# Gated-delta and spatial-gating mixer block followed by a top-2 expert layer

A Trainium2 kernel in Tile, and a series of changes to it. Each change is traced through the code, then its result is given.

The kernel runs a mixer on 512 tokens of width 1024, adds the scaled residual, normalizes each row, and routes every token to two of 16 experts. Most products use operands split into a high and a low part, which TensorE multiplies as three matmuls into PSUM. Buffers are placed by hand in one slab at fixed KB offsets per partition, so many names share the same bytes over time; `GR_RAW` and `GR_HI` list the slots for raw and split expert weights. Tile orders accesses to overlapping bytes as the code writes them, and `K` and `issue_after` add further order. The inputs of experts 1 to 15 are gathered by Pool from `hD` into five `XG` buffers, and a `tc.If` block handles experts with more than 128 tokens.

## The inputs

The reference program's inputs, by name, type and shape:

~~~text
x: float32 [1, 512, 1024]
w_in: float32 [1, 1024, 8208]
conv_w: float32 [1, 4, 3072]
a_log: float32 [1, 8]
dt_bias: float32 [1, 8]
dn_norm_g: float32 [1, 128]
w_dn_out: float32 [1, 1024, 1024]
sgu_ln_g: float32 [1, 1024]
sgu_ln_b: float32 [1, 1024]
spatial_w: float32 [1, 8, 128, 128]
spatial_b: float32 [1, 8, 128]
w_sgu_out: float32 [1, 1024, 1024]
w_out: float32 [1, 1024, 1024]
ln1_g: float32 [1, 1024]
ln1_b: float32 [1, 1024]
router_group_w: float32 [1, 1024, 4]
router_group_b: float32 [1, 4]
router_expert_w: float32 [1, 1024, 16]
router_expert_b: float32 [1, 16]
expert_w_gate: float32 [1, 16, 1024, 256]
expert_w_up: float32 [1, 16, 1024, 256]
expert_w_down: float32 [1, 16, 256, 1024]
ln2_g: float32 [1, 1024]
ln2_b: float32 [1, 1024]
~~~

## The kernel

This version passes the check below. Parts that the changes do not touch are left out, as marked.

~~~python
import math
from collections import deque
from contextlib import ExitStack
import numpy as np
import concourse.bass as bass
import concourse.tile as tile
from concourse import mybir
from concourse._compat import with_exitstack
F32 = mybir.dt.float32
F32R = mybir.dt.float32r
F16 = mybir.dt.float16
BF16 = mybir.dt.bfloat16
I32 = mybir.dt.int32
AF = mybir.ActivationFunctionType
ALU = mybir.AluOpType
AX = mybir.AxisListType
D = 1024
S = 512
NT = 4
H = 8
KT = 8
NE = 16
FF = 256
ALPHA = 2.0 ** 0.25
LN_EPS = 1e-5
NORM_EPS = 1e-6
NEG = -1e30
CAP = 128
NBLK = S // CAP
COLS = {"q": 0, "k": 1024, "v": 2048, "z": 3072, "ab": 4096, "u": 4112, "vs": 5136, "gdn": 6160, "gsgu": 7184}
@with_exitstack
def body(ctx: ExitStack, tc: tile.TileContext, P: dict, out):
    nc = tc.nc
    V, A, G, T, SP = nc.vector, nc.scalar, nc.gpsimd, nc.tensor, nc.sync
    psA = ctx.enter_context(tc.tile_pool(name="psA", bufs=4, space=bass.MemoryType.PSUM))
    psB = ctx.enter_context(tc.tile_pool(name="psB", bufs=4, space=bass.MemoryType.PSUM))
    dram = ctx.enter_context(tc.tile_pool(name="dram", bufs=1, space=bass.MemoryType.DRAM))
    AKB = 196
    CKB = 11.75
    n_all = int((AKB + CKB) * 256)
    first = nc.sbuf_base
    slab = nc.alloc_sbuf_tensor("slab", [128, n_all], F32)
    base = -(-first // 32) * 32
    uid = [0]
    def place(off, n, dt, parts=128):
        uid[0] += 1
        return nc.alloc_sbuf_tensor_at(f"r{uid[0]}", [parts, n], dt, offset=base + off * 4).ap()
    def shaped(ap, shape):
        names = "abcd"[:len(shape)]
        if len(shape) == 1:
            return ap
        return ap.rearrange(f"p ({' '.join(names)}) -> p {' '.join(names)}", **{n: v for n, v in zip(names[1:], shape[1:])})
    def reg(kb, *shape, dt=F32):
        n = int(np.prod(shape))
        o = int(round(kb * 256))
        assert o + n <= n_all, (kb, shape)
        return shaped(place(o, n, dt), shape)
    def regr(kb, *shape):
        return reg(kb, *shape, dt=F32R)
    def both(kb, *shape):
        return reg(kb, *shape), regr(kb, *shape)
    f_ = lambda ap: ap.bitcast(F32)
    def pa():
        t = psA.tile([128, 512], F32, name="pa")
        return t
    def pb():
        t = psB.tile([128, 512], F32, name="pb")
        return t
    def v3(ap, b=128):
        return ap.rearrange("p (a b) -> p a b", b=b)
    coff = [AKB * 256]
    def carve(off, shape, dt, parts=128):
        half = dt in (F16, BF16)
        n = int(np.prod(shape))
        w = (n + 1) // 2 if half else n
        assert off + w <= n_all, (off, shape)
        return shaped(place(off, n, dt, parts), shape), off + -(-w // 8) * 8
    def cst(*shape, dt=F32, parts=128):
        ap, coff[0] = carve(coff[0], shape, dt, parts)
        return ap
    def temps(kb, limit_kb):
        o = [int(kb * 256)]
        def get(*shape, dt=F32, parts=128):
            ap, o[0] = carve(o[0], shape, dt, parts)
            assert o[0] <= limit_kb * 256, (kb, o)
            return ap
        return get
# ... lines 88 to 92 left out
    def bcast(src_ap, n):
        return bass.AP(tensor=src_ap.tensor, offset=src_ap.offset, ap=[[0, 128], [1, n]])
    def brow(al, src_ap, n):
        t = al(n)
        SP.dma_start(t, bcast(src_ap, n))
        return t
    XR = reg(104, NT, D)
    XHI = regr(0, KT, S)
    XLO = regr(16, KT, S)
    x_in = P["x"][0].rearrange("(i p) d -> p i d", p=128)
    def xload(n):
        SP.dma_start(XR[:, :, n * 256:n * 256 + 256], x_in[:, :, n * 256:n * 256 + 256])
    xload(0)
    w_in = P["w_in"][0]
    K = tc.keep_in_program_order
    WRAW = [32, 40, 48]
    WHI = [56, 64]
    wcnt = [0]
    def split(raw, lo, hi, eng=V, pin=lambda ins: ins):
        pin(A.activation(hi, raw, AF.Copy))
        pin(eng.tensor_tensor(lo, raw, f_(hi), ALU.subtract))
# ... lines 114 to 127 left out
    class Pieces:
        def __init__(self, aps):
            self.aps, self.kn = aps, aps[0].shape[1]
        def __getitem__(self, ix):
            p, k, c = ix
            return self.aps[k // self.kn][p, k % self.kn, c]
    def wload(src, fetched=None, pin=lambda ins: ins):
        parts, i = fetched or wfetch(src)
        kn, n = parts[0][0].shape[1:]
        his = [regr(WHI[i % 2] + m * 8 / len(parts), kn, n) for m in range(len(parts))]
        for (raw, lo), hi in zip(parts, his):
            split(raw, lo, hi, V, pin)
        return Pieces(his), Pieces([lo for _, lo in parts])
    def wcol(name, cch):
        return w_in[:, COLS[name] + cch * 256:COLS[name] + (cch + 1) * 256]
    def whalf(src, cg, kh):
        return src[kh * 512:kh * 512 + 512, cg * 512:cg * 512 + 512]
# ... lines 145 to 156 left out
    for o, nm in ((0, "conv_w"), (96, "sgu_ln_g"), (104, "sgu_ln_b"), (112, "ln1_g"), (120, "ln1_b")):
        v = P[nm][0]
        v = v.rearrange("j (n c) -> (j n) c", c=128) if nm == "conv_w" else v.rearrange("(n c) -> n c", c=128)
        SP.dma_start(rows[o:o + v.shape[0]], v)
    mixer_only = coff[0]
# ... lines 162 to 167 left out
    def warm(n):
        p = pb()
        for _ in range(n):
            K(T.matmul(p[:, 0:128], ones, ones, start=True, stop=True))
    def xturn(k):
        p = pb()
        for i in range(NT):
            K(T.transpose(p[:, i * 128:(i + 1) * 128], XR[:, i, k * 128:(k + 1) * 128], ident))
        K(A.activation(XHI[:, k, :], p, AF.Copy))
        K(V.tensor_tensor(XLO[:, k, :], p, f_(XHI[:, k, :]), ALU.subtract))
    def mm3(o, lh, ll, rh, rl, first, last, pin=lambda ins: ins):
        pin(T.matmul(o, lh, rh, start=first, stop=False))
        pin(T.matmul(o, lh, rl, start=False, stop=False))
        pin(T.matmul(o, ll, rh, start=False, stop=last))
    def chan_tile(w, j, rh=None, rl=None, pin=lambda ins: ins):
        whi, wlo = w
        p = pa()
        for k in range(KT):
            mm3(p, whi[:, k, j * 128:(j + 1) * 128], wlo[:, k, j * 128:(j + 1) * 128],
                XHI[:, k, :] if rh is None else rh(k), XLO[:, k, :] if rl is None else rl(k),
                k == 0, k == KT - 1, pin)
        return p
    def tok_half(p, w, i, kh, lh=None, ll=None, cs=slice(0, 512), pin=lambda ins: ins, ks=range(4)):
        whi, wlo = w
        ts = slice(i * 128, (i + 1) * 128)
        for k in ks:
            mm3(p, (XHI if lh is None else lh)[:, kh * 4 + k, ts], (XLO if ll is None else ll)[:, kh * 4 + k, ts],
                whi[:, k, cs], wlo[:, k, cs], kh + k == 0, kh == 1 and k == 3, pin)
    def tok_group(src, cg, use):
# ... lines 197 to 205 left out
    Z = reg(168, NT, D)
    def z_use(cg, pin=lambda ins: ins):
        return lambda i, p: pin(A.activation(Z[:, i, cg * 512:(cg + 1) * 512], p, AF.Silu))
    warm(8)
    pz = [pa() for _ in range(NT)]
    def z_first(w, kh, m):
        for i in range(NT):
            tok_half(pz[i], w, i, kh, pin=K, ks=range(2 * m, 2 * m + 2))
# ... lines 214 to 228 left out
    HC = (H, NT)
# ... lines 230 to 288 left out
    gcd = dram.tile([32, 128], F32, name="gcd")
    SP.dma_start(gcd, gcT)
    QK = reg(136, NT, H, 128)
    DM = QK
    KTr = reg(72, H, S)
    QTr = reg(88, H, S)
    VT = reg(104, NT, H, 128)
    AT = reg(120, NT, H, 128)
    XM = reg(152, NT, H, 128)
    YM = AT
    CONV = [192, 194]
    ccnt = [0]
    def scratch(*shape):
        ccnt[0] += 1
        return reg(CONV[ccnt[0] % 2], *shape)
    def conv_silu(p, n, dst):
        acc = scratch(S)
        wc = lambda j: colT[:, j * 24 + n:j * 24 + n + 1]
        A.activation(acc, p, AF.Copy, scale=wc(3))
        for s in (1, 2, 3):
            V.scalar_tensor_tensor(acc[:, s:], p[:, :S - s], wc(3 - s), acc[:, s:], op0=ALU.mult, op1=ALU.add)
        return A.activation(dst, acc, AF.Silu)
# ... lines 311 to 316 left out
    def a_matrix(h):
        p = pkk[h]
        for c in range(NT):
            V.scalar_tensor_tensor(AT[:, c, h], p[:, c * 128:(c + 1) * 128], fk[:, h, c:c + 1], DM[:, c, h],
                                   op0=ALU.mult, op1=ALU.mult)
# ... lines 322 to 324 left out
    for h in range(H):
        if h % 2 == 0:
            w = wload(wcol("k", h // 2)) if h else w_k0
        p = chan_tile(w, h % 2)
        silu = conv_silu(p, 8 + h, KTr[:, h])
# ... lines 330 to 339 left out
        if h == 1:
            for c in range(NT):
                with tc.issue_after(silu.ins):
                    G.affine_select(out=DM[:, c], in_=DM[:, c], compare_op=ALU.is_ge, fill=NEG, base=0,
                                    pattern=[[0, 8], [1, 128]], channel_multiplier=-1)
# ... lines 345 to 351 left out
    PRD = reg(160, 256)
    XD = reg(184, 32, 32)
    XDT = reg(188, 32, 32)
    dA = dram.tile([4, 32, 32, 32], F32, name="dA")
    dX = dram.tile([4, 32, 32, 32], F32, name="dX")
    dY = dram.tile([4, 32, 32, 32], F32, name="dY")
# ... lines 358 to 410 left out
    def block_q(c, hs):
# ... lines 412 to 415 left out
        if hs.start:
            V.tensor_copy(xm[:, :, 0:96], v3(p[:, 0:384], 96))
            G.memset(YM[:, c], 0.0)
            if c % 2 == 1:
                us = slice((c - 1) * H, (c + 1) * H)
                for j in range(4):
                    ps_ = slice(32 * j, 32 * j + 32)
                    SP.dma_start(YMu[ps_, us, ps_], dY[j, us].rearrange("u s t -> s u t"))
        else:
            A.activation(xm[:, :, 0:96], v3(p[:, 0:384], 96), AF.Copy)
    def block_level(n, c, hs):
# ... lines 427 to 433 left out
        elif hs.start:
            A.activation(ym[:n], pv, AF.Copy, scale=-1.0)
        else:
            V.tensor_scalar(ym[:n], pv, -1.0, None, op0=ALU.mult)
    fv = deque([wfetch(wcol("v", 0)), wfetch(wcol("v", 1))])
# ... lines 439 to 462 left out
    SS = reg(184, H, 128)
    QS = reg(188, H, 128)
    KD = reg(192, H, 128)
    B128 = lambda ap: ap[:, :, None].to_broadcast([128, 4, 128])
    for c in range(NT):
# ... lines 468 to 475 left out
        for hh in range(2):
# ... lines 477 to 495 left out
            if c < NT - 1:
# ... lines 497 to 499 left out
                if c == 0:
                    V.tensor_copy(SS[:, hs], v3(p))
                else:
                    for u in range(4):
                        h = hh * 4 + u
# ... lines 505 to 509 left out
            if c > 0:
                V.tensor_tensor(QK[:, c, hs], v3(p), QS[:, hs], ALU.add)
            else:
                A.activation(QK[:, c, hs], v3(p), AF.Copy)
    UG = [both(152 + 2 * gi, S) for gi in range(8)]
# ... lines 515 to 519 left out
    def rsqrt(y, t, a):
        n = t.shape[1]
        yi, ti = y.bitcast(I32), t.bitcast(I32)
        V.tensor_scalar(yi, ti, 1, None, op0=ALU.logical_shift_right)
        V.tensor_tensor(yi, magic.to_broadcast([128, n]), yi, ALU.subtract)
        for _ in range(3):
            V.tensor_tensor(a, y, y, ALU.mult)
            V.scalar_tensor_tensor(a, a, -0.5, t, op0=ALU.mult, op1=ALU.mult)
            V.scalar_tensor_tensor(y, a, 1.5, y, op0=ALU.add, op1=ALU.mult)
    OHI = regr(72, NT, H, 128)
    OLO = regr(88, NT, H, 128)
# ... lines 531 to 547 left out
    VS = reg(104, NT, D)
# ... lines 549 to 551 left out
    WSR = reg(120, 8, 128)
    WST = reg(124, 8, 128)
    EG = reg(128, 8, 128)
# ... lines 555 to 572 left out
    def ln_part(ap, i, n, parts):
        w = D // parts
        V.bn_stats(st[:, i, n], ap[:, n * w:(n + 1) * w])
    def rstd_steps(c):
        yi = rst.bitcast(I32)
        V.tensor_scalar(yi[:, c], lnt.bitcast(I32)[:, c], 1, None, op0=ALU.logical_shift_right)
        V.tensor_tensor(yi[:, c], magic, yi[:, c], ALU.subtract)
        V.tensor_scalar(lnt[:, c], lnt[:, c], -0.5, None, op0=ALU.mult)
        for _ in range(3):
            V.tensor_scalar(lna[:, c], rst[:, c], rst[:, c], lnt[:, c], op0=ALU.mult, op1=ALU.mult)
            V.tensor_scalar(rst[:, c], lna[:, c], 1.5, rst[:, c], op0=ALU.add, op1=ALU.mult)
    def ln_stats(i, parts):
        V.bn_aggr(mv[:, i], st[:, i, 0:parts])
        c = slice(i, i + 1)
        V.tensor_scalar(lnt[:, c], mv[:, i, 1:2], LN_EPS, None, op0=ALU.add)
        rstd_steps(c)
        V.scalar_tensor_tensor(nmr[:, c], mv[:, i, 0:1], -1.0, rst[:, c], op0=ALU.mult, op1=ALU.mult)
    for i in range(NT):
        ln_part(VS[:, i], i, 0, 2)
        ln_part(VS[:, i], i, 1, 2)
        ln_stats(i, 2)
        V.tensor_scalar(VS[:, i], VS[:, i], rst[:, i:i + 1], nmr[:, i:i + 1], op0=ALU.mult, op1=ALU.add)
    GHI = regr(136, 8, S)
    SG = [reg(188, 4, 128), reg(190, 4, 128)]
    SIG = [reg(184, S), reg(186, S)]
    w1 = wload(wcol("gdn", 0))
    first_gates, done = [], []
    for j in range(2):
        first_gates.append(chan_tile(w1, j, pin=lambda ins: done.append(ins) or ins))
        A.activation(SIG[j], first_gates[j], AF.Sigmoid)
    for gi in range(8):
        p = pb()
        with tc.issue_after(done[23].ins):
            for i in range(NT):
                T.matmul(p[:, i * 128:(i + 1) * 128], VS[:, i, gi * 128:(gi + 1) * 128], WST[:, gi], start=True,
                         stop=True)
        s_ = SG[gi % 2]
        V.scalar_tensor_tensor(s_, v3(p), colT[:, 96 + gi:97 + gi], EG[:, gi, None, :].to_broadcast([128, 4, 128]),
                               op0=ALU.mult, op1=ALU.add)
        u_, gl_ = UG[gi]
        G.tensor_tensor(u_, u_, s_.rearrange("p a b -> p (a b)"), ALU.mult)
        A.activation(GHI[:, gi], u_, AF.Copy)
        V.tensor_tensor(gl_, u_, f_(GHI[:, gi]), ALU.subtract)
    YHI = regr(104, 8, S)
    YLO = regr(168, 8, S)
    YT = [reg(188, S), reg(190, S)]
    HT = reg(120, NT, D)
    for i in range(NT):
        SP.dma_start(HT[:, i, :], x_in[:, i, :])
    for cch in range(4):
        cols = slice(cch * 256, (cch + 1) * 256)
        if cch:
            w1 = wload(wcol("gdn", cch))
            for j in range(2):
                p = chan_tile(w1, j)
                A.activation(SIG[j], p, AF.Sigmoid)
        w2 = wload(P["w_dn_out"][0][:, cols])
        for j in range(2):
            p = chan_tile(w2, j, lambda k: OHI[:, :, k], lambda k: OLO[:, :, k])
            V.tensor_tensor(YT[j], p, SIG[j], ALU.mult)
        w3 = wload(wcol("gsgu", cch))
        for j in range(2):
            p = chan_tile(w3, j)
            A.activation(SIG[j], p, AF.Sigmoid)
        w4 = wload(P["w_sgu_out"][0][:, cols])
        for j in range(2):
            n = cch * 2 + j
            p = chan_tile(w4, j, lambda k: GHI[:, k], lambda k: UG[k][1])
            V.tensor_tensor(SIG[j], p, SIG[j], ALU.mult)
            G.tensor_tensor(YT[j], YT[j], SIG[j], ALU.add)
            A.activation(YHI[:, n], YT[j], AF.Copy)
            V.tensor_tensor(YLO[:, n], YT[j], f_(YHI[:, n]), ALU.subtract)
    GR_RAW = [0, 8, 16, 24, 72, 80, 88, 96, 136, 144, 152, 104, 112, 64, 176, 160]
    GR_HI = [56, 32, 40, 48]
    order = []
    for e in range(NE + 1):
        if e < NE:
            order += [(e, 0), (e, 1)]
        if e > 0:
            order.append((e - 1, 2))
    raws, ready = {}, {}
    free, at, nload, last_load = deque(GR_RAW), {}, [0], [None]
    def eload():
        n = nload[0]
        if n >= len(order):
            return
        nload[0] += 1
        e, part = order[n]
        kb = at[n] = free.popleft()
        if part < 2:
            raw, lo = both(kb, 4, 512)
            ks = slice(part * 512, part * 512 + 512)
            SP.dma_start(raw[:, :, 0:FF], P["expert_w_gate"][0][e][ks].rearrange("(k p) f -> p k f", p=128))
            SP.dma_start(raw[:, :, FF:512], P["expert_w_up"][0][e][ks].rearrange("(k p) f -> p k f", p=128))
        else:
            raw, lo = both(kb, 2, D)
            last_load[0] = SP.dma_start(raw, P["expert_w_down"][0][e].rearrange("(k p) d -> p k d", p=128))
        raws[order[n]] = raw, lo
    def esplit(n, later=False):
        if n >= len(order):
            return
        e, part = order[n]
        raw, lo = raws[order[n]]
        kb = GR_HI[n % len(GR_HI)] if n else GR_RAW[-1]
        hi = regr(kb, 4, 512) if part < 2 else regr(kb, 2, D)
        ready[order[n]] = hi, lo
        halves = (slice(0, 2), slice(2, 4)) if part < 2 else (slice(0, 1), slice(1, 2))
        for s in halves:
            K(A.activation(hi[:, s], raw[:, s], AF.Copy))
        def rest():
            for s in halves:
                K(V.tensor_tensor(lo[:, s], raw[:, s], f_(hi[:, s]), ALU.subtract))
        if later:
            return rest
        rest()
    LNR = reg(184, 2, D)
    def ln_rows(gname, bname, dst):
        SP.dma_start(dst[:, 0], bcast(P[gname][0], D))
        SP.dma_start(dst[:, 1], bcast(P[bname][0], D))
    ln_rows("ln1_g", "ln1_b", LNR)
    wr = reg(192, KT, 20)
    SP.dma_start(wr[:, :, 0:4], P["router_group_w"][0].rearrange("(k p) n -> p k n", p=128))
    SP.dma_start(wr[:, :, 4:20], P["router_expert_w"][0].rearrange("(k p) n -> p k n", p=128))
    late = temps(early[0] / 256, early[1] / 256)
    rb = late(20)
    SP.dma_start(rb[:, 0:4], bcast(P["router_group_b"][0], 4))
# ... lines 699 to 712 left out
    def out_half(cg, i, kh, cs=slice(0, 512)):
        if kh == 0:
            po[cg, i] = pa()
        p = po[cg, i][:, 0:cs.stop - cs.start]
        tok_half(p, wq[cg, kh], i, kh, YHI, YLO, cs, *([K] if cg else []))
        if kh == 1:
            hc = HT[:, i, cg * 512 + cs.start:cg * 512 + cs.stop]
            V.scalar_tensor_tensor(hc, hc, ALPHA, p, op0=ALU.mult, op1=ALU.add)
            V.bn_stats(st[:, i, cg + (cs.start > 0)], hc)
# ... lines 722 to 729 left out
    hD = dram.tile([S, D], F32, name="hD")
# ... lines 731 to 733 left out
    rt = temps(48, 52)
    jp2 = rt(128, dt=I32)
    G.iota(jp2, pattern=[[1, 128]], base=0, channel_multiplier=-1)
    upper_s = late(128, dt=BF16)
    V.tensor_scalar(upper_s, jp2, 0.0, None, op0=ALU.is_gt)
    ones_b = late(128, dt=BF16)
    V.memset(ones_b, 1.0)
    iof, irb, pid = late(16), late(128, dt=BF16), late(1)
    G.iota(iof, pattern=[[1, 16]], base=0, channel_multiplier=0, allow_small_or_imprecise_dtypes=True)
    G.iota(irb, pattern=[[1, 128]], base=0, channel_multiplier=0, allow_small_or_imprecise_dtypes=True)
    G.iota(pid, pattern=[[0, 1]], base=0, channel_multiplier=1, allow_small_or_imprecise_dtypes=True)
    below, places = late(4, 4), late(2, 4)
    G.iota(below, pattern=[[1, 4], [-1, 4]], base=0, channel_multiplier=0, allow_small_or_imprecise_dtypes=True)
    V.tensor_scalar(below, below, 0.0, None, op0=ALU.is_gt)
    G.iota(places, pattern=[[1, 2], [1, 4]], base=-3, channel_multiplier=0, allow_small_or_imprecise_dtypes=True)
    eps1 = late(1)
    G.memset(eps1, LN_EPS)
    lns = late(NT)
    A.activation(lns[:, 0:1], eps1, AF.Sqrt)
    PT = [reg(192 + n, 2, 128) for n in range(4)]
    RO = reg(54, NT, 2, 128, dt=BF16)
    EO, EA, rk2 = cst(NT, 2, 16), cst(NT, 16, dt=BF16), cst(NT, 2)
    TE = late(NT, 2, 2, 16, dt=BF16)
    OH0 = reg(52, NT, 128)
    cmp, ra, rb_, oh2, s16 = rt(5, 4, 4), rt(5, 4), rt(5, 4), rt(2, 5, 4), rt(16)
    def normalize(i, w):
        a, b = HT[:, i, 0:w], HT[:, i, w:D]
        A.activation(b, b, AF.Identity, scale=rst[:, i:i + 1], bias=nmr[:, i:i + 1])
        G.tensor_tensor(b, b, LNR[:, 0, w:D], ALU.mult)
        G.tensor_tensor(b, b, LNR[:, 1, w:D], ALU.add)
        V.scalar_tensor_tensor(a, a, rst[:, i:i + 1], LNR[:, 1, 0:w], op0=ALU.mult, op1=ALU.add)
    ptc, plg, ptl = [0], [], {}
    def transposes(i, cch):
        p = pb()
        for u in range(2):
            k = cch * 2 + u
            K(T.transpose(p[:, u * 128:(u + 1) * 128], HT[:, i, k * 128:(k + 1) * 128], ident))
        ptl[i, cch] = PT[ptc[0] % 4]
        ptc[0] += 1
        A.activation(ptl[i, cch], v3(p[:, 0:256]), AF.Copy)
    def logits_part(i, cch):
        if not plg:
            plg.append(pa())
        lp = plg[0][32 * i:32 * i + 20, 0:128]
        for u in range(2):
            k = cch * 2 + u
            K(T.matmul(lp, wrg[:, k, :], ptl[i, cch][:, u], start=k == 0, stop=k == KT - 1))
        if cch == 3:
            A.activation(lgT, lp, AF.Copy)
    def rank_one_hot(ro, rk, i):
        for n in range(2):
            V.tensor_scalar(ro[:, i, n], irb, rk[:, i, n:n + 1], None, op0=ALU.is_equal)
    def finish(i):
        w = 384 if i < NT - 2 else D
        plt[i] = pb()
        K(T.transpose(plt[i][:, :20], lgT, ident[:20, :20]))
        c = slice(i, i + 1)
        V.bn_aggr(mv[:, i], st[:, i, 0:2 + (i == NT - 1)])
        A.activation(lns[:, c], mv[:, i, 1:2], AF.Sqrt, bias=eps1)
        V.tensor_scalar(lnt[:, c], mv[:, i, 1:2], -0.5, -0.5 * LN_EPS, op0=ALU.mult, op1=ALU.add)
        a, b = HT[:, i, 0:w], HT[:, i, w:D]
        V.scalar_tensor_tensor(a, a, mv[:, i, 0:1], LNR[:, 0, 0:w], op0=ALU.subtract, op1=ALU.mult)
        V.reciprocal(rst[:, c], lns[:, c])
        V.tensor_scalar(lna[:, c], rst[:, c], rst[:, c], lnt[:, c], op0=ALU.mult, op1=ALU.mult)
        V.tensor_scalar(rst[:, c], lna[:, c], 1.5, rst[:, c], op0=ALU.add, op1=ALU.mult)
        V.scalar_tensor_tensor(nmr[:, c], mv[:, i, 0:1], -1.0, rst[:, c], op0=ALU.mult, op1=ALU.mult)
        if w < D:
            A.activation(b, b, AF.Identity, scale=rst[:, i:i + 1], bias=nmr[:, i:i + 1])
            G.tensor_tensor(b, b, LNR[:, 0, w:D], ALU.mult)
            G.tensor_tensor(b, b, LNR[:, 1, w:D], ALU.add)
        V.scalar_tensor_tensor(a, a, rst[:, i:i + 1], LNR[:, 1, 0:w], op0=ALU.mult, op1=ALU.add)
        stored[i] = SP.dma_start(hD[i * 128:(i + 1) * 128], HT[:, i])
    def choose(i):
        V.scalar_tensor_tensor(lgb, gsb[:, 0], nmr[:, i:i + 1], gsb[:, 1], op0=ALU.mult, op1=ALU.add)
        V.scalar_tensor_tensor(lg[:, i], plt[i][:, :20], rst[:, i:i + 1], lgb, op0=ALU.mult, op1=ALU.add)
        gj = lambda ap: ap.rearrange("p (g j) -> p g j", j=4)
        lj = gj(lg[:, i])
        full = [128, 5, 4, 4]
        V.tensor_tensor(cmp, lj[:, :, None, :].to_broadcast(full), lj[:, :, :, None].to_broadcast(full), ALU.is_ge)
        V.tensor_tensor(cmp, cmp, below[:, None].to_broadcast(full), ALU.mult)
        V.tensor_reduce(ra, cmp, axis=AX.X, op=ALU.add)
        V.tensor_reduce(rb_, cmp.rearrange("p g j k -> p g k j"), axis=AX.X, op=ALU.add)
        V.tensor_tensor(ra, ra, rb_, ALU.subtract)
        V.tensor_tensor(oh2, ra[:, None].to_broadcast([128, 2, 5, 4]),
                        places[:, :, None].to_broadcast([128, 2, 5, 4]), ALU.is_le)
        goh = oh2[:, 0, 0, :, None].to_broadcast([128, 4, 4])
        V.tensor_tensor(gj(EA[:, i]), oh2[:, 1, 1:5], goh, ALU.mult)
        V.tensor_tensor(gj(EO[:, i, 0]), oh2[:, 0, 1:5], goh, ALU.mult)
        V.tensor_tensor(EO[:, i, 1], EA[:, i], EO[:, i, 0], ALU.subtract)
    def ranks(i):
        p = pb()
        for m in range(i + 1):
            K(T.matmul(p[:, 0:16], upper_s if m == i else ones_b, EA[:, m], start=m == 0, stop=m == i))
        for n in range(2):
            V.scalar_tensor_tensor(s16, EO[:, i, n], 1.0, p[:, 0:16], op0=ALU.mult, op1=ALU.mult,
                                   accum_out=rk2[:, i, n:n + 1])
        rank_one_hot(RO, rk2, i)
        V.tensor_scalar(OH0[:, i], RO[:, i, 0], EO[:, i, 0, 0:1], None, op0=ALU.mult)
        V.scalar_tensor_tensor(OH0[:, i], RO[:, i, 1], EO[:, i, 1, 0:1], OH0[:, i], op0=ALU.mult, op1=ALU.add)
        V.tensor_scalar(TE[:, i, :, 0], EO[:, i], float(128 * i), None, op0=ALU.mult)
        V.tensor_scalar(TE[:, i, :, 1], EO[:, i], pid, None, op0=ALU.mult)
    p0 = []
    def dispatch(i):
        for n in range(2):
            if i == 0:
                p0.append(pa())
            K(T.matmul(p0[n], OH0[:, i], HT[:, i, n * 512:(n + 1) * 512], start=i == 0, stop=i == NT - 1))
    stored, plt = {}, {}
    for step in """c0a t00 t10 t01 c0b l00 l10 l01 t11 t20 t30 c1a l11 l20 l30 t02 t03 t21 t31 c1b l02 l03 l21 l31 c2a f0 s0 g0
# ... lines 843 to 847 left out
        elif kind == "e":
            out_half(1, NT - 1, int(step[2] == "b"), slice(v[0] * 256, v[0] * 256 + 256))
        else:
            {"t": transposes, "l": logits_part, "f": finish, "g": choose, "r": ranks, "d": dispatch, "s": esplit}[kind](*v)
    eload()
    with tc.issue_after(stored[NT - 1].ins):
        eload()
    nxt = [2]
    def splits(n=1):
        for _ in range(n):
            esplit(nxt[0])
            nxt[0] += 1
    NL = 12
# ... lines 861 to 863 left out
    XG = [reg(o, D) for o in (184, 188, 192, 0, 4)]
    K(A.activation(XG[0][:, 0:512], p0[0], AF.Copy))
    K(A.activation(XG[0][:, 512:D], p0[1], AF.Copy))
    def rank_tokens(dst, ro):
        p = pb()
        for i in range(NT):
            for n in range(2):
                for m in range(2):
                    K(T.matmul(p[:, 0:16], ro[:, i, n], TE[:, i, n, m], start=i + n + m == 0,
                               stop=i == NT - 1 and n + m == 2))
        V.tensor_copy(dst, p[:, 0:16])
    XGH, XGL = regr(168, KT, 128), regr(172, KT, 128)
    FHH = cst(2, 128, dt=F32R)
    FHL = carve(mixer_only, (2, 128), F32R)[0]
    ZROW = NL * CAP
    yD = dram.tile([ZROW + 1, D], F32, name="yD")
    Y_LAST, yo = [], {}
    E0 = 3
    def store(e):
        SP.dma_start(yD[e * CAP:(e + 1) * CAP], yo[e])
    OHT = [regr(o, S) for o in (188, 190, 192, 194)]
    def turn(e, hh):
        if e >= NE:
            return
        p = pb()
        for u in range(4):
            k = hh * 4 + u
            K(T.transpose(p[:, u * 128:(u + 1) * 128], XG[e % 5][:, k * 128:(k + 1) * 128], ident))
        hs = slice(hh * 4, hh * 4 + 4)
        K(A.activation(XGH[:, hs], v3(p), AF.Copy))
        K(V.tensor_tensor(XGL[:, hs], v3(p), f_(XGH[:, hs]), ALU.subtract))
    pgu = {}
    used, owed, kept = [0], [0], deque()
    def release():
        n = used[0]
        used[0] += 1
        if n == 0:
            eload()
            return
        if owed[0]:
            owed[0] -= 1
            kept.extend((at[n], at[n] + 4))
        else:
            free.append(at[n])
            eload()
    def kmm3(*args):
        K(T.matmul(args[0], args[1], args[3], start=args[5], stop=False))
        K(T.matmul(args[0], args[1], args[4], start=False, stop=False))
        K(T.matmul(args[0], args[2], args[3], start=False, stop=args[6]))
    def gate_up(e, part):
        if e >= NE:
            return
        if part == 0:
            pgu[e] = pa()
        wh, wl = ready[(e, part)]
        for k in range(4):
            kk = part * 4 + k
            kmm3(pgu[e], XGH[:, kk], XGL[:, kk], wh[:, k], wl[:, k], kk == 0, kk == KT - 1)
        release()
    def down(e, n):
# ... lines 924 to 939 left out
        if n == 0:
            yo[e] = reg(kept.popleft(), D) if e >= E0 else XG[(e + 2) % 5]
        K(A.activation(yo[e][:, ns], p, AF.Copy, scale=w_))
        if n == 1 and e < E0:
            store(e)
    def swiglu(e):
        if e < NE:
            K(A.activation(SGB, pgu[e][:, 0:FF], AF.Silu))
            K(V.tensor_tensor(SGB, SGB, pgu[e][:, FF:512], ALU.mult))
    acc = {}
    def rows_of_last(i, n, ms, pool=pb):
        if ms[0] == 0:
            acc[i, n] = pool()
        for m in ms:
            for y in Y_LAST[m]:
                K(T.matmul(acc[i, n], OHT[m][:, i * 128:(i + 1) * 128], y[:, n * 512:(n + 1) * 512],
                           start=m == 0 and y is Y_LAST[m][0], stop=m == NE - NL - 1 and y is Y_LAST[m][1]))
# ... lines 957 to 963 left out
    rks = V.tensor_copy(cmi, cmx)
    def gather(e):
        if e < NE:
            return G.indirect_dma_start(out=XG[e % 5], out_offset=None, in_=hD,
                                        in_offset=bass.IndirectOffsetOnAxis(ap=idx[:, e:e + 1], axis=0))
    second = gather(1)
    eload()
    eload()
    turn(0, 0)
    turn(0, 1)
    esplit(1)
    gate_up(0, 0)
    gt = cst(NT, 2)
    ge, pg, gm = rt(NT, 4), rt(NT), rt(NT)
    ml, e2, t1, eid, s32 = rt(NT, 2), rt(NT), rt(NT), cst(NT, 2), rt(NT, 2, 16)
    with tc.issue_after(rks.ins):
        V.tensor_reduce(gm, lg[:, :, 0:4], axis=AX.X, op=ALU.max)
        V.tensor_tensor(ge, lg[:, :, 0:4], gm[:, :, None].to_broadcast([128, NT, 4]), ALU.subtract)
# ... lines 982 to 993 left out
    yO = dram.tile([(NBLK - 1) * NE * CAP, D], F32, name="yO")
    iD = dram.tile([(NBLK - 1) * NE, CAP, 1], I32, name="iD")
    with tc.issue_after(second.ins):
        most = nc.values_load(cmi[0:1, 0:1], min_val=0, max_val=S,
                              skip_runtime_bounds_check_because="a count of tokens")
    gto = cst(NT, 2)
    with tc.If(most > CAP):
        OW, OX, OXT, OY = reg(40, 2048), reg(192, D), reg(48, KT, 128), reg(192, D)
        OS, OFT = reg(52, FF), reg(53, FF)
        ORO = reg(48, NT, 2, 128, dt=BF16)
        oidx, ork, oi = cst(16, dt=I32), cst(NT, 2), cst(1, dt=I32)
        V.tensor_scalar(gto, rk2, float(CAP), None, op0=ALU.is_ge)
        V.tensor_tensor(gto, gt, gto, ALU.mult)
        V.tensor_copy(ork, rk2)
        with tc.For_i(0, NBLK - 1, 1) as bo:
            V.tensor_scalar(ork, ork, float(CAP), None, op0=ALU.subtract)
            for i in range(NT):
                rank_one_hot(ORO, ork, i)
            rank_tokens(oidx, ORO)
            SP.dma_start(iD[bass.ds(bo * NE, NE)].rearrange("e p o -> p (e o)"), oidx)
        with tc.For_i(0, NE, 1) as eo:
            wex = lambda nm, r: P[nm][0][bass.ds(eo, 1)].rearrange("o (k p) f -> p (o k) f", p=128)[:, r]
            with tc.For_i(0, NBLK - 1, 1) as bo:
                SP.dma_start(oi, iD[bass.ds(bo * NE + eo, 1)].rearrange("b p o -> p (b o)"))
                G.indirect_dma_start(out=OX, out_offset=None, in_=hD,
                                     in_offset=bass.IndirectOffsetOnAxis(ap=oi[:, 0:1], axis=0))
                for hh in range(2):
                    p = pb()
                    for u in range(4):
                        k = hh * 4 + u
                        T.transpose(p[:, u * 128:(u + 1) * 128], OX[:, k * 128:(k + 1) * 128], ident)
                    V.tensor_copy(OXT[:, hh * 4:hh * 4 + 4], v3(p))
                p = pa()
                OGU = OW.rearrange("p (k f) -> p k f", f=512)
                for hh in range(2):
                    ks = slice(hh * 4, hh * 4 + 4)
                    SP.dma_start(OGU[:, :, 0:FF], wex("expert_w_gate", ks))
                    SP.dma_start(OGU[:, :, FF:512], wex("expert_w_up", ks))
                    for k in range(4):
                        T.matmul(p, OXT[:, hh * 4 + k], OGU[:, k], start=hh + k == 0, stop=hh * 4 + k == KT - 1)
                A.activation(OS, p[:, 0:FF], AF.Silu)
                V.tensor_tensor(OS, OS, p[:, FF:512], ALU.mult)
                p = pb()
                for f in range(2):
                    T.transpose(p[:, f * 128:(f + 1) * 128], OS[:, f * 128:(f + 1) * 128], ident)
                V.tensor_copy(OFT, p[:, 0:256])
                OD = OW.rearrange("p (k d) -> p k d", d=D)
                SP.dma_start(OD, wex("expert_w_down", slice(0, 2)))
                for n in range(2):
                    p = pa()
                    ns = slice(n * 512, (n + 1) * 512)
                    for f in range(2):
                        T.matmul(p, OFT[:, f * 128:(f + 1) * 128], OD[:, f, ns], start=f == 0, stop=f == 1)
                    V.tensor_copy(OY[:, ns], p)
                SP.dma_start(yO[bass.ds(eo * ((NBLK - 1) * CAP) + bo * CAP, CAP)], OY)
        osl, oslf = cst(NT, 2, dt=I32), cst(NT, 2)
        V.tensor_scalar(oslf, rk2, float(-CAP), 0.0, op0=ALU.add, op1=ALU.max)
        V.scalar_tensor_tensor(oslf, eid, float((NBLK - 1) * CAP), oslf, op0=ALU.mult, op1=ALU.add)
        V.tensor_copy(osl, oslf)
        for i in range(NT):
            for n in range(2):
                G.indirect_dma_start(out=OX, out_offset=None, in_=yO,
                                     in_offset=bass.IndirectOffsetOnAxis(ap=osl[:, i, n:n + 1], axis=0))
                V.scalar_tensor_tensor(HT[:, i], OX, gto[:, i, n:n + 1], HT[:, i], op0=ALU.mult, op1=ALU.add)
    A.activation(gto[:, 0, 0:1], ones[:, 0:1], AF.Silu)
    SGB = cst(FF)
    behind = V.memset(gto[:, 0, 1:2], 0.0)
    with tc.issue_after(behind.ins):
        K(V.memset(SGB[0:4], 0.0))
        GE, GB = cst(NT, 2, 16), cst(NT, 2, 3, 16, dt=BF16)
        V.tensor_tensor(GE, EO, gt[:, :, :, None].to_broadcast([128, NT, 2, 16]), ALU.mult)
        for n in range(3):
            V.tensor_copy(GB[:, :, :, n], GE)
            if n < 2:
                V.tensor_tensor(GE, GE, GB[:, :, :, n], ALU.subtract)
        slf, ovr = cst(NT, 2), cst(NT, 2)
        V.tensor_scalar(ovr, rk2, float(CAP), None, op0=ALU.is_ge)
        V.scalar_tensor_tensor(slf, eid, float(CAP), rk2, op0=ALU.mult, op1=ALU.add)
        V.scalar_tensor_tensor(slf, ovr, float(ZROW), slf, op0=ALU.mult, op1=ALU.add)
        V.tensor_scalar(sli, slf, float(ZROW), None, op0=ALU.min)
        rs4 = cst(NT, NE - NL, 2)
        V.tensor_tensor(rs4.rearrange("p i e n -> p i n e"), EO[:, :, :, NL:NE],
                        rk2[:, :, :, None].to_broadcast([128, NT, 2, NE - NL]), ALU.mult)
        V.tensor_reduce(rkv, rs4, axis=AX.X, op=ALU.add)
        V.scalar_tensor_tensor(rkv, EA[:, :, NL:NE], -1.0, rkv, op0=ALU.add, op1=ALU.add)
    EPS2 = LN_EPS / ALPHA ** 2
    eps2 = cst(1)
    G.memset(eps2, EPS2)
    gather(2)
    K(SP.dma_start(yD[ZROW:ZROW + 1].rearrange("o (a b) -> (o a) b", b=FF), SGB[0:4]))
    splits()
    gate_up(0, 1)
    gather(3)
    gather(4)
    p = pb()
    for i in range(NT):
        for n in range(2):
            T.matmul(p[:, 0:48], RO[:, i, n], GB[:, i, n].rearrange("p a b -> p (a b)"),
                     start=i + n == 0, stop=i == NT - 1 and n == 1)
    V.tensor_copy(gsl, p[:, 0:16])
    V.tensor_tensor(gsl, gsl, p[:, 16:32], ALU.add)
    V.tensor_tensor(gsl, gsl, p[:, 32:48], ALU.add)
    turn(1, 0)
    splits()
    turn(1, 1)
    swiglu(0)
    splits()
    rkD = dram.tile([(NE - NL) * NT, 128], BF16, name="rkD")
    p = pb()
    T.transpose(p[:(NE - NL) * NT, :128], rke.rearrange("p e i -> p (e i)"), ident)
    rkT = cst(128, parts=(NE - NL) * NT, dt=BF16)
    A.activation(rkT, p[:(NE - NL) * NT, :128], AF.Copy)
    SP.dma_start(rkD, rkT)
    for e in range(NE):
        if E0 <= e < NL and (e == E0 or not (e - E0) % 2 == 0):
            owed[0] += 1
        gate_up(e + 1, 0)
        if e == NE - 2:
            LNR2 = reg(free.pop(), 2, D)
            ln_rows("ln2_g", "ln2_b", LNR2)
        if e < NE - 2:
            splits()
        p = pb()
        for f in range(2):
            K(T.transpose(p[:, f * 128:(f + 1) * 128], SGB[:, f * 128:(f + 1) * 128], ident))
        K(A.activation(FHH, v3(p[:, 0:256]), AF.Copy))
        K(V.tensor_tensor(FHL, v3(p[:, 0:256]), f_(FHH), ALU.subtract))
        turn(e + 2, 0)
        if e == NE - 1:
            for n in range(2):
                K(V.tensor_tensor(HT[:, 0], HT[:, 0], YG[0][n], ALU.add))
            rows_of_last(1, 0, (0, 1))
        gate_up(e + 1, 1)
        splits()
        turn(e + 2, 1)
        if e <= E0:
            gather(e + 5)
        if e == E0:
            gather(e + 6)
        if e >= E0:
            gather(e + 7)
        if e == E0:
            kept_rk = kept.popleft()
            OHR = reg(kept_rk, NE - NL, NT, 128, dt=BF16)
            SP.dma_start(OHR, bass.AP(tensor=rkD.tensor, offset=rkD.offset,
                                      ap=[[0, 128], [NT * 128, NE - NL], [128, NT], [1, 128]]))
        swiglu(e + 1)
        splits()
        down(e, 0)
        down(e, 1)
        if e == NE - 2:
            rows_of_last(0, 0, (0, 1))
            rows_of_last(0, 1, (0, 1))
        if NL - 2 <= e < NE - 2:
            m = e - NL + 2
            K(V.tensor_scalar(OHT[m], OHR[:, m].rearrange("p i t -> p (i t)"), pid, None, op0=ALU.is_equal))
        if e == NL:
            with tc.issue_after(last_load[0].ins):
                for m in range(E0, NL):
                    store(m)
        if e == NE - 3:
            YG = [yo[m] for m in range(E0, NL)] + [reg(kept_rk, D)]
# ... lines 1156 to 1158 left out
            YG = [YG[i * 2:i * 2 + 2] for i in range(NT)]
# ... lines 1160 to 1170 left out
    JUNK, HA = reg(56, D), reg(32, NT, D)
    def total(i):
        for n in range(2):
            h_ = HT[:, i, n * 512:(n + 1) * 512]
            K(V.scalar_tensor_tensor(h_, acc[i, n], 1.0, h_, op0=ALU.mult, op1=ALU.add, accum_out=lsm[:, i, n:n + 1]))
        K(V.tensor_scalar(lnm[:, i:i + 1], lsm[:, i, 0:1], lsm[:, i, 1:2], -1.0 / D, op0=ALU.add, op1=ALU.mult))
        K(A.activation(JUNK, HT[:, i], AF.Square, bias=lnm[:, i:i + 1], accum_out=lss[:, i:i + 1]))
        K(A.activation(lsd[:, i:i + 1], lss[:, i:i + 1], AF.Sqrt, scale=1.0 / D, bias=eps2))
    def inv_std(i):
        c = slice(i, i + 1)
        K(V.tensor_scalar(lnt[:, c], lss[:, c], -0.5 / D, -0.5 * EPS2, op0=ALU.mult, op1=ALU.add))
        K(V.reciprocal(rst[:, c], lsd[:, c]))
        K(V.tensor_scalar(lna[:, c], rst[:, c], rst[:, c], lnt[:, c], op0=ALU.mult, op1=ALU.mult))
        K(V.tensor_scalar(rst[:, c], lna[:, c], 1.5, rst[:, c], op0=ALU.add, op1=ALU.mult))
        K(V.tensor_tensor(nmr[:, c], lnm[:, c], rst[:, c], ALU.mult))
    def half1(i, w):
        K(V.scalar_tensor_tensor(HA[:, i, 0:w], HT[:, i, 0:w], lnm[:, i:i + 1], LNR2[:, 0, 0:w], op0=ALU.add, op1=ALU.mult))
    def half2(i, w):
        a, b = HA[:, i, 0:w], HT[:, i, w:D]
        K(A.activation(b, b, AF.Identity, scale=rst[:, i:i + 1], bias=nmr[:, i:i + 1]))
        K(V.scalar_tensor_tensor(a, a, rst[:, i:i + 1], LNR2[:, 1, 0:w], op0=ALU.mult, op1=ALU.add))
        K(G.tensor_tensor(b, b, LNR2[:, 0, w:D], ALU.mult))
        K(G.tensor_tensor(b, b, LNR2[:, 1, w:D], ALU.add))
        SP.dma_start(out_v[:, i, 0:w], a)
        SP.dma_start(out_v[:, i, w:D], b)
# ... lines 1196 to 1199 left out
    ALL = tuple(range(NE - NL))
# ... lines 1201 to 1213 left out
_INS = ["x", "w_in", "conv_w", "a_log", "dt_bias", "dn_norm_g", "w_dn_out", "sgu_ln_g", "sgu_ln_b", "spatial_w",
        "spatial_b", "w_sgu_out", "w_out", "ln1_g", "ln1_b", "router_group_w", "router_group_b", "router_expert_w",
        "router_expert_b", "expert_w_gate", "expert_w_up", "expert_w_down", "ln2_g", "ln2_b"]
def kernel(**inputs):
# ... lines 1218 to 1221 left out
    for name in _INS:
        a = np.ascontiguousarray(inputs[name])
        arrays[f"in_{name}_dram"] = a
        params[name] = nc.dram_tensor(f"in_{name}_dram", a.shape, mybir.dt.from_np(a.dtype), kind="ExternalInput").ap()
    out = nc.dram_tensor("out_0_dram", (1, S, D), F32, kind="ExternalOutput").ap()
    with tile.TileContext(nc) as tc:
        body(tc, params, out)
    r = run_bass_kernel_spmd(nc, [arrays], core_ids=[0])
    return r.results[0]["out_0_dram"]
~~~

## The check

Each version is built for the chip and then run in the instruction-level simulator with its race detector on. The run must end, and the outputs must be finite and agree with the reference within bounds. A version can fail by a data race (a PSUM bank conflict among them), a semaphore race, a deadlock, NaN or inf, wrong values, a read of memory that it has not written, or a refusal by the build. The simulator fills memory that was never written with NaN and refuses most reads of bytes that still belong to an earlier tile. Tile gives a tile its slot at its first write; tiles of one tag take their slots in the order in which the code first writes them, while other ready work may be reordered; a deadlock over slots is found when the kernel is built.

## Change 1, to the kernel above

~~~diff
--- before.py
+++ after.py
@@ -642,7 +642,7 @@
             G.tensor_tensor(YT[j], YT[j], SIG[j], ALU.add)
             A.activation(YHI[:, n], YT[j], AF.Copy)
             V.tensor_tensor(YLO[:, n], YT[j], f_(YHI[:, n]), ALU.subtract)
-    GR_RAW = [0, 8, 16, 24, 72, 80, 88, 96, 136, 144, 152, 104, 112, 64, 176, 160]
+    GR_RAW = [0, 8, 16, 24, 72, 80, 88, 96, 136, 144, 152, 160, 104, 112, 64, 176]
     GR_HI = [56, 32, 40, 48]
     order = []
     for e in range(NE + 1):
~~~

The change moves 160 forward in `GR_RAW`, so 104, 112, 64 and 176 each come one place later and 176 becomes `GR_RAW[-1]`. Two things are to be checked: whether the `hi` that `esplit(0)` writes at `GR_RAW[-1]` covers no bytes of `YLO` that a later `out_half` reads, and whether each reordered `eload` slot is filled only after its old contents are last read.

`esplit(0)` takes `kb = GR_HI[n % len(GR_HI)] if n else GR_RAW[-1]`, which is now 176. `hi = regr(kb, 4, 512)` is 8 KB per partition, so it spans 176 to 184. `YLO = regr(168, 8, S)` has eight rows of 2 KB, and its rows 4 to 7 are exactly 176 to 184. `out_half` with `kh` equal to 1 hands those rows to `mm3` as `ll`.

`finish(3)` aggregates `st[:, i, 0:2 + (i == NT - 1)]`, three entries, and the third needs `cg` 1 with `cs.start > 0`. The "e" branch, `out_half(1, NT - 1, ...)`, supplies it, and the printed steps up to `s0` hold no "e" step. So `esplit(0)` writes `hi` first, and the matmuls then read expert 0's weights in place of `YLO`.

The second place is sound. Slots 104, 112, 64 and 176 are popped one load later. Slot 160 comes sooner, but it held `UG[4]` to `UG[7]`, last read by the `w4` tiles before any `eload()` call.

Verdict: it reads memory that it has not written, or goes out of bounds.

Result: the version read memory that it had not written, or went out of bounds.

~~~text
RuntimeError: Attempt to read data for sbuf tensor r208_3149 (id: 214) accessed memory that's potentially conflicting with
  - r325_4428 (line 47, id: 331)
~~~

## Change 2, to the kernel above

~~~diff
--- before.py
+++ after.py
@@ -1079,12 +1079,15 @@
     EPS2 = LN_EPS / ALPHA ** 2
     eps2 = cst(1)
     G.memset(eps2, EPS2)
-    gather(2)
+    with tc.issue_after(behind.ins):
+        for e in range(2, 5):
+            gather(e)
     K(SP.dma_start(yD[ZROW:ZROW + 1].rearrange("o (a b) -> (o a) b", b=FF), SGB[0:4]))
     splits()
     gate_up(0, 1)
-    gather(3)
-    gather(4)
+    turn(1, 0)
+    splits()
+    turn(1, 1)
     p = pb()
     for i in range(NT):
         for n in range(2):
@@ -1093,9 +1096,6 @@
     V.tensor_copy(gsl, p[:, 0:16])
     V.tensor_tensor(gsl, gsl, p[:, 16:32], ALU.add)
     V.tensor_tensor(gsl, gsl, p[:, 32:48], ALU.add)
-    turn(1, 0)
-    splits()
-    turn(1, 1)
     swiglu(0)
     splits()
     rkD = dram.tile([(NE - NL) * NT, 128], BF16, name="rkD")
~~~

The change puts `gather(2)` to `gather(4)` together under `issue_after(behind.ins)` and moves `turn(1, 0)`, `splits()` and `turn(1, 1)` ahead of the `gsl` matmuls. Two things are to be checked: whether the `hi` written by the moved `splits()` leaves `RO` intact for the `gsl` matmuls, and whether the gathers write `XG[2]`, `XG[3]` and `XG[4]` only after earlier accesses of those bytes.

`nxt` starts at 2. The `splits()` before `gate_up(0, 1)` runs `esplit(2)`, whose `hi` lies at `GR_HI[2]`, 40. The moved `splits()` runs `esplit(3)`: `order[3]` is `(1, 1)`, and `hi = regr(kb, 4, 512)` at `GR_HI[3]` spans 48 to 56 in four rows of 2 KB. `RO = reg(54, NT, 2, 128, dt=BF16)` is 1024 elements of 2 bytes, so it occupies 54 to 56, exactly row 3 of that `hi`.

The second half, `slice(2, 4)`, is copied there by ScalarE, and only afterwards does the code reach `T.matmul(p[:, 0:48], RO[:, i, n], ...)`. The matmuls therefore read expert 1's weights where the one-hots stood, and `gsl` is built from them.

The gathers are in order. `behind` is a Vector memset and the gathers are Pool instructions, so `issue_after` adds no edge to them. `XG[2]` at 192 shares bytes with `OX`, and `XG[3]` and `XG[4]` at 0 to 8 with the `lo` that `gate_up(0, 0)` reads; both accesses stand earlier, so the writes wait.

Verdict: it reads memory that it has not written, or goes out of bounds.

Result: the version read memory that it had not written, or went out of bounds.

~~~text
RuntimeError: Attempt to read data for sbuf tensor r314_4273 (id: 320) accessed memory that's potentially conflicting with
  - r388_5034 (line 47, id: 394)
~~~

## Change 3, to the kernel above

~~~diff
--- before.py
+++ after.py
@@ -1058,6 +1058,7 @@
     A.activation(gto[:, 0, 0:1], ones[:, 0:1], AF.Silu)
     SGB = cst(FF)
     behind = V.memset(gto[:, 0, 1:2], 0.0)
+    gbehind = G.memset(gto[:, 1, 0:1], 0.0)
     with tc.issue_after(behind.ins):
         K(V.memset(SGB[0:4], 0.0))
         GE, GB = cst(NT, 2, 16), cst(NT, 2, 3, 16, dt=BF16)
@@ -1079,12 +1080,15 @@
     EPS2 = LN_EPS / ALPHA ** 2
     eps2 = cst(1)
     G.memset(eps2, EPS2)
-    gather(2)
+    with tc.issue_after(behind.ins):
+        for e in range(2, 5):
+            gather(e)
     K(SP.dma_start(yD[ZROW:ZROW + 1].rearrange("o (a b) -> (o a) b", b=FF), SGB[0:4]))
     splits()
     gate_up(0, 1)
-    gather(3)
-    gather(4)
+    turn(1, 0)
+    splits()
+    turn(1, 1)
     p = pb()
     for i in range(NT):
         for n in range(2):
@@ -1093,9 +1097,6 @@
     V.tensor_copy(gsl, p[:, 0:16])
     V.tensor_tensor(gsl, gsl, p[:, 16:32], ALU.add)
     V.tensor_tensor(gsl, gsl, p[:, 32:48], ALU.add)
-    turn(1, 0)
-    splits()
-    turn(1, 1)
     swiglu(0)
     splits()
     rkD = dram.tile([(NE - NL) * NT, 128], BF16, name="rkD")
~~~

The change adds the Pool memset `gbehind`, groups three gathers under `issue_after(behind.ins)`, and moves both `turn(1, ...)` calls and the `splits()` between them ahead of the `gsl` matmuls. Two things are to be checked: whether `RO` still holds its one-hots at the `gsl` matmuls after `esplit(3)` writes its `hi`, and whether the gathers into `XG` follow all earlier accesses of their bytes.

`esplit(2)` runs before `gate_up(0, 1)` with its `hi` at 40 to 48, and the next call, now ahead of the `gsl` matmuls, is `esplit(3)` with `GR_HI[3 % 4]`, which is 48. Part `(1, 1)` makes `hi` four rows of 512 words: 48, 50, 52 and 54 KB, ending at 56. `RO` starts at 54 and holds 4 × 2 × 128 BF16 values, 2 KB, so its bytes are row 3 of `hi`.

`K(A.activation(hi[:, s], raw[:, s], AF.Copy))` with `s` equal to `slice(2, 4)` replaces every one-hot. The eight `T.matmul` calls with `RO[:, i, n]` follow in the code and depend on that write, so they take weight bits as one-hots, and the gates in `gsl` are lost.

The gathers do not suffer. `gbehind` writes only `gto[:, 1, 0:1]`, and the block names `behind`, a Vector instruction, so the Pool gathers get no edge from it. Byte overlap still holds them: `OX` and `OY` at 192 and the `lo` of part 0 at 0 to 8 have their accesses earlier in the code.

Verdict: it reads memory that it has not written, or goes out of bounds.

Result: the version read memory that it had not written, or went out of bounds.

~~~text
RuntimeError: Attempt to read data for sbuf tensor r314_4273 (id: 320) accessed memory that's potentially conflicting with
  - r388_5035 (line 47, id: 394)
~~~

## Change 4, to the kernel above

~~~diff
--- before.py
+++ after.py
@@ -1058,6 +1058,7 @@
     A.activation(gto[:, 0, 0:1], ones[:, 0:1], AF.Silu)
     SGB = cst(FF)
     behind = V.memset(gto[:, 0, 1:2], 0.0)
+    gbehind = G.memset(gto[:, 1, 0:1], 0.0)
     with tc.issue_after(behind.ins):
         K(V.memset(SGB[0:4], 0.0))
         GE, GB = cst(NT, 2, 16), cst(NT, 2, 3, 16, dt=BF16)
@@ -1079,12 +1080,13 @@
     EPS2 = LN_EPS / ALPHA ** 2
     eps2 = cst(1)
     G.memset(eps2, EPS2)
-    gather(2)
+    with tc.issue_after(gbehind.ins):
+        for e in range(2, 5):
+            gather(e)
     K(SP.dma_start(yD[ZROW:ZROW + 1].rearrange("o (a b) -> (o a) b", b=FF), SGB[0:4]))
     splits()
     gate_up(0, 1)
-    gather(3)
-    gather(4)
+    turn(1, 0)
     p = pb()
     for i in range(NT):
         for n in range(2):
@@ -1093,7 +1095,6 @@
     V.tensor_copy(gsl, p[:, 0:16])
     V.tensor_tensor(gsl, gsl, p[:, 16:32], ALU.add)
     V.tensor_tensor(gsl, gsl, p[:, 32:48], ALU.add)
-    turn(1, 0)
     splits()
     turn(1, 1)
     swiglu(0)
~~~

The change adds the Pool memset `gbehind`, issues `gather(2)` to `gather(4)` after it, and moves only `turn(1, 0)` ahead of the `gsl` matmuls. Two things are to be checked: whether everything written between `gate_up(0, 1)` and the `gsl` matmuls leaves `RO` and `GB` intact, and whether the gathers write `XG[2]`, `XG[3]` and `XG[4]` only after earlier accesses of those bytes.

`turn(1, 0)` writes a `pb()` tile, `XGH[:, 0:4]` at 168 to 170 and `XGL[:, 0:4]` at 172 to 174. `gate_up(0, 1)` writes `pgu[0]`, and its `release()` calls `eload()`, which fills a `GR_RAW` slot; those slots span 0 to 32, 64 to 120, 136 to 168 and 176 to 184. `RO` is at 54 to 56 and `GB` comes from `cst`, beyond 196, so none of these writes reaches either. `esplit(3)`, whose `hi` spans 48 to 56, still stands after the last addition to `gsl`. Rows 0 to 3 of `XGH` were last read by `gate_up(0, 0)`, while `gate_up(0, 1)` reads rows 4 to 7.

`gbehind` is a Pool memset, so `issue_after(gbehind.ins)` puts the three Pool gathers behind it. `XG[2]` covers 192 to 196, used by `OX` and `OY` inside the earlier `tc.If`. `XG[3]` and `XG[4]` cover 0 to 8, the `lo` that `gate_up(0, 0)` read; `release()` with `n == 0` returns without `free.append(at[n])`, so that slot takes no new load. Tile makes each gather wait for these earlier accesses.

Verdict: it passes the check.

Result: the version passed the check.

## Change 5, to the kernel above

~~~diff
--- before.py
+++ after.py
@@ -784,7 +784,7 @@
         for n in range(2):
             V.tensor_scalar(ro[:, i, n], irb, rk[:, i, n:n + 1], None, op0=ALU.is_equal)
     def finish(i):
-        w = 384 if i < NT - 2 else D
+        w = 384 if i < NT - 1 else D
         plt[i] = pb()
         K(T.transpose(plt[i][:, :20], lgT, ident[:20, :20]))
         c = slice(i, i + 1)
~~~

The change makes `finish(2)` split its row at column 384, so ScalarE and Pool normalize the remaining columns, as for tiles 0 and 1. Two things are to be checked: whether columns 384 to `D` of `HT[:, 2]` get their full normalization before `stored[2]` and `dispatch(2)` read them, and whether `rst`, `nmr` and `LNR` hold the right values when ScalarE and Pool read them.

With `i` equal to 2, `w` is 384, so `a` is columns 0 to 383 and `b` columns 384 to 1023, 1024 in all. VectorE forms `(a - mean) * g`, then multiplies by `rst` and adds `LNR[:, 1, 0:w]`. For `b`, an ACTIVATE computes `func(scale * in + bias)`, as the Trainium skill's page "ScalarE: Activation LUTs" states; with `nmr` equal to `-mean * rst` that is `(b - mean) * rst`. Pool multiplies by `LNR[:, 0, w:D]` and adds `LNR[:, 1, w:D]`. `stored[i]` follows in `finish` and reads all of `HT[:, i]`, so it waits for both parts. The matmuls of `dispatch(2)` read the same bytes and carry the same dependencies.

`rst[:, c]` gets its Newton step and `nmr[:, c]` is written before the ACTIVATE, so ScalarE reads final values. `LNR` spans 184 to 192. `XG[0]` at 184 is written from `p0`, which closes only after every `dispatch`. `gather(1)` writes 188 to 192 and reads `hD`, so it follows `stored[2]`. Both come after Pool's reads.

Verdict: it passes the check.

Result: the version passed the check.

## Change 6, on top of change 4

~~~diff
--- before.py
+++ after.py
@@ -1080,7 +1080,7 @@
     EPS2 = LN_EPS / ALPHA ** 2
     eps2 = cst(1)
     G.memset(eps2, EPS2)
-    with tc.issue_after(gbehind.ins):
+    with tc.issue_after(behind.ins):
         for e in range(2, 5):
             gather(e)
     K(SP.dma_start(yD[ZROW:ZROW + 1].rearrange("o (a b) -> (o a) b", b=FF), SGB[0:4]))
~~~

The change puts `gather(2)` to `gather(4)` under `issue_after` of the Vector memset `behind` instead of the Pool memset `gbehind`. Two things are to be checked: whether the gathers write `XG[2]`, `XG[3]` and `XG[4]` only after `OX` and `gate_up(0, 0)` are done with those bytes, and whether `idx` and `hD` are complete at the earliest point where the gathers can run.

`behind` is issued on VectorE and a gather on Pool, and `issue_after` gives an edge only to instructions on the named engine, so the gathers lose their edge to `gbehind` and keep those of the data. `XG[2]` at 192 to 196 has the bytes of `OX` and `OY`; their accesses stand in the `tc.If`, which is scheduled as one unit, and `gather(2)` follows it in the code, so its write waits for the block. `XG[3]` and `XG[4]` at 0 to 8 are the `lo` of part 0. The second matmul of each `kmm3` call in `gate_up(0, 0)` stands before the `tc.If` and reads that `lo`, so both writes wait for it. `release()` at `n == 0` does not return the slot, so no weight load lands there.

`gather(3)` and `gather(4)` write no byte used in the `tc.If` and may run ahead of it. They read `hD` whole, so every `stored[i]` write precedes them. They read columns of `idx`, which `second = gather(1)` also reads before the `tc.If`; the writes of `idx` stand earlier and bind each reader.

Verdict: it passes the check.

Result: the version passed the check.

## Change 7, on top of change 4

~~~diff
--- before.py
+++ after.py
@@ -1095,8 +1095,6 @@
     V.tensor_copy(gsl, p[:, 0:16])
     V.tensor_tensor(gsl, gsl, p[:, 16:32], ALU.add)
     V.tensor_tensor(gsl, gsl, p[:, 32:48], ALU.add)
-    splits()
-    turn(1, 1)
     swiglu(0)
     splits()
     rkD = dram.tile([(NE - NL) * NT, 128], BF16, name="rkD")
~~~

The change deletes the `splits()` and `turn(1, 1)` calls that stood between the `gsl` additions and `swiglu(0)`. Two things are to be checked: whether `XGH[:, 4:8]` and `XGL[:, 4:8]` hold expert 1's tokens when `gate_up(1, 1)` reads them, and whether `ready` holds every part before the `gate_up` or `down` that uses it, with `nxt` one step behind.

Rows 4 to 7 of `XGH` and `XGL` are written by `turn(e, 1)`, since `hs` is `slice(hh * 4, hh * 4 + 4)`. `turn(0, 1)` runs before the `tc.If` and fills them from `XG[0]`. With `turn(1, 1)` gone, the next such call is `turn(e + 2, 1)` in the loop; at `e` equal to 0 it is `turn(2, 1)`, and it stands after `gate_up(e + 1, 1)`. So `gate_up(1, 1)` multiplies expert 0's features 512 to 1023 by expert 1's weights and adds them to `pgu[1]`, whose first half came from expert 1's tokens. The bytes are written and finite, so nothing is refused, but `swiglu(1)` and `down(1, n)` work on a mixed sum.

The parts stay available. Up to `e` equal to 14, `nxt` enters iteration `e` at 3e + 4, while `gate_up(e + 1, 0)` and `gate_up(e + 1, 1)` need 3e + 2 and 3e + 3. `down(e, 0)` needs 3e + 4, which the first `splits()` supplies; at `e` equal to 14 the second supplies 46 and the third 47, which `down(15, 0)` needs. Only expert 1's tokens get wrong outputs.

Verdict: it gives wrong values.

Result: the version gave wrong values.

~~~text
output 0 (1, 512, 1024): relative error 3.199e-02 (under 2e-2 is asked for); farthest at (0, 178, 839): -1.0109467506408691 for -1.6543687582015991
~~~
